# A change to a kernel

A Trainium2 kernel in raw Bass for eight cores. Each change is traced through the code before it is run; then its result is given, and at the end why.

## The inputs

From the reference program:

~~~python
D_MODEL = 1024
BATCH = 8
SEQ = 4096
DEPTH = 2
D_MIX = D_MODEL
D_A = D_MIX // 2
D_B = D_MIX - D_A
CHUNK = 128
H_A = 4
HD_A = D_A // H_A
H_B = 4
HD_B = D_B // H_B
CONV_W = 31
D_FF = 4 * D_MODEL
IN_COLS = 2 * D_A + 2 * D_B
EPS = 1e-6
def setup_inputs(seed: int = 0) -> dict:
    key = jax.random.key(seed)
    ks = jax.random.split(key, 20)
    f32 = jnp.float32
    nrm = lambda k, shape, scale: jax.random.normal(k, shape, f32) * scale
    return {
        "x": jax.random.normal(ks[0], (BATCH, SEQ, D_MODEL), f32),
        "norm1_g": 1.0 + nrm(ks[1], (DEPTH, D_MODEL), 0.05),
        "w_in": nrm(ks[2], (DEPTH, D_MODEL, IN_COLS), D_MODEL ** -0.5),
        "sgu_ln_g": 1.0 + nrm(ks[3], (DEPTH, D_A), 0.05),
        "sgu_ln_b": nrm(ks[4], (DEPTH, D_A), 0.02),
        "sgu_w": nrm(ks[5], (DEPTH, H_A, CHUNK, CHUNK), CHUNK ** -0.5),
        "sgu_b": 1.0 + nrm(ks[6], (DEPTH, H_A, CHUNK), 0.1),
        "conv_w": nrm(ks[7], (DEPTH, CONV_W, D_B), CONV_W ** -0.5),
        "conv_b": nrm(ks[8], (DEPTH, D_B), 0.02),
        "conv_ln_g": 1.0 + nrm(ks[9], (DEPTH, D_B), 0.05),
        "conv_ln_b": nrm(ks[10], (DEPTH, D_B), 0.02),
        "w_out": nrm(ks[11], (DEPTH, D_MIX, D_MODEL), D_MIX ** -0.5),
        "norm2_g": 1.0 + nrm(ks[12], (DEPTH, D_MODEL), 0.05),
        "w_ff1": nrm(ks[13], (DEPTH, D_MODEL, D_FF), D_MODEL ** -0.5),
        "w_ff2": nrm(ks[14], (DEPTH, D_FF, D_MODEL), D_FF ** -0.5),
        "final_g": 1.0 + nrm(ks[15], (D_MODEL,), 0.05),
    }
~~~

## The kernel

This version passes the check below. Parts that the changes do not touch are left out, as marked.

~~~python
import numpy as np
from contextlib import ExitStack
import concourse.bass as bass
import concourse.mybir as mybir
from concourse.bass_utils import run_bass_kernel_spmd
F32 = mybir.dt.float32
BF16 = mybir.dt.bfloat16
AF = mybir.ActivationFunctionType
ALU = mybir.AluOpType
AX = mybir.AxisListType
D = 1024
T = 4096
NL = 2
TP = 2048
NPAIR = T // TP
NSTEP = NPAIR * NL
NT = TP // 512
DFF = 4096
EPS = 1e-6
NSLOT = 5
NREQ = 40
KW = 31
PH = 8
CH = 16
GA = 128 // CH
NM = TP // PH
NQ = (KW - 1 + PH - 1) // PH + 1
HALO = NQ - 1
NS = NQ * PH
O_G1, O_G2, O_GF, O_SLG, O_SLB, O_CB, O_CG, O_CBE = 0, 16, 32, 40, 48, 56, 120, 184
NPV = 248
T_WS, T_BIAS = 0, 1024
NPT = 2048
NTAP = 64 * NS
class Events:
    def __init__(self, nc, stack, noted, strict):
        self.nc, self.stack, self.noted, self.strict = nc, stack, noted, strict
        self.sems, self.count = {}, {}
    def sem(self, name):
        if name not in self.sems:
            self.sems[name] = self.stack.enter_context(self.nc.semaphore("s_" + name))
        return self.sems[name]
    def up(self, name, *key, by=1):
        self.count[name] = self.count.get(name, 0) + by
        self.noted[(name,) + key] = self.count[name]
        return self.sem(name), by
    def at(self, name, *key):
        v = self.noted[(name,) + key] if self.strict else self.noted.get((name,) + key, 1)
        return self.sem(name), v
class Engine:
    def __init__(self, e):
        self.e, self.seen = e, {}
    def wait_ge(self, sem, value):
        if self.seen.get(sem.name, 0) < value:
            self.e.wait_ge(sem, value)
            self.seen[sem.name] = value
def build_pass(noted, place, strict):
    nc = bass.Bass("TRN2", target_bir_lowering=False)
    xT = nc.dram_tensor("xT", [D, T], F32, kind="ExternalInput").ap()
    w_in = nc.dram_tensor("w_in", [2 * D, 2048], F32, kind="ExternalInput").ap()
    w_out = nc.dram_tensor("w_out", [2 * D, D], F32, kind="ExternalInput").ap()
    w_ff1 = nc.dram_tensor("w_ff1", [2 * D, DFF], F32, kind="ExternalInput").ap()
    w_ff2 = nc.dram_tensor("w_ff2", [2 * DFF, D], F32, kind="ExternalInput").ap()
    pv_d = nc.dram_tensor("pv", [128, NPV], F32, kind="ExternalInput").ap()
    pt_d = nc.dram_tensor("pt", [128, NPT], F32, kind="ExternalInput").ap()
    tp_d = nc.dram_tensor("tp", [128, NTAP], F32, kind="ExternalInput").ap()
    outT = nc.dram_tensor("outT", [D, T], F32, kind="ExternalOutput").ap()
    xsd = nc.dram_tensor("xsd", [D, TP], F32, kind="Internal").ap()
    tapd = nc.dram_tensor("tapd", [8, 128, 5120], BF16, kind="Internal").ap()
    wmd = nc.dram_tensor("wmd", [128, 1024], BF16, kind="Internal").ap()
    spd = nc.dram_tensor("spd", [4, 128, TP], BF16, kind="Internal").ap()
    gad = nc.dram_tensor("gad", [4, 128, TP], BF16, kind="Internal").ap()
    st = ExitStack()
    sb = lambda name, shape, dt: st.enter_context(nc.sbuf_tensor(name, shape, dt))
    XR = sb("X", [128, 3, 8, 512], F32)
    H = sb("H", [128, 8, TP], BF16)
    U = sb("U", [128, 4, TP], BF16)
    VF = sb("VF", [128, 16, 512], BF16)
    GPC = sb("GP", [128, 4, GA, HALO + NM], BF16)
    W = sb("W", [128, NSLOT, 8, 512], BF16)
    RT = sb("RT", [128, 4, 512], F32)
    NSD = sb("NSD", [128, 2, 512], F32)
    SQN = sb("SQN", [128, 8, 512], BF16)
    TAIL = sb("TAIL", [128, 2, 4, GA, HALO], BF16)
    PV = sb("PV", [128, NPV], F32)
    TAPS = sb("TAPS", [128, 64, NS], BF16)
    MASK = sb("MASK", [128, CH], BF16)
    WM = sb("WM", [128, 8, 128], BF16)
    ADD = sb("ADD", [128, 8, 128], F32)
    ONESB = sb("ONESB", [128, 128], BF16)
    ONESJ = sb("ONESJ", [128, 128], BF16)
    NEGJ = sb("NEGJ", [128, 128], BF16)
    CBS = sb("CBS", [128, 8], F32)
    CBC = sb("CBC", [128, 64], F32)
    ST = sb("ST", [128, 16, 6], F32)
    MV = sb("MV", [128, 16, 2], F32)
    SDV = sb("SDV", [128, 16], F32)
    RV = sb("RV", [128, 16], F32)
    EPSC = sb("EPSC", [128, 1], F32)
    PSA = st.enter_context(nc.psum_tensor("ps", [128, 4096], F32))
    ev = Events(nc, st, noted, strict)
    up, at = ev.up, ev.at
    def bank(b, n=1):
        return PSA[:, b * 512:(b + n) * 512]
    tsl = lambda t: slice(t * 512, (t + 1) * 512)
    pvc = lambda off, i: PV[:, off + i: off + i + 1]
    VN = VF
    Fb = VF[:].rearrange("p (t h) c -> p t h c", t=2)
    VF_f32 = VF[:].rearrange("p a b -> p (a b)").bitcast(F32)
    PT = VF_f32[:, 0:NPT]
    NJF = VF_f32[:, NPT:NPT + 128]
    WMN = VF[:].rearrange("p a b -> p (a b)")[:, 2 * NPT + 256:2 * NPT + 256 + 1024]
    RTB = RT[:].rearrange("p a b -> p (a b)").bitcast(BF16)
    ug = lambda t, h: RTB[:, ((4 * t + h) % 8) * 512:((4 * t + h) % 8 + 1) * 512]
    GV = SQN[:].rearrange("p a b -> p (a b)").bitcast(F32)
    def gv(n):
        return RT[:, n % 4, :] if n // 4 % 2 == 0 else GV[:, (n % 4) * 512:(n % 4 + 1) * 512]
    cview = lambda gi: GPC[:, gi, :, :].rearrange("p a m -> p (a m)")[:, 0:TP]
    chunked = lambda ap: ap.rearrange("p (n j c) -> p n j c", j=PH, n=4)
    def phased(ap, t):
        return ap.rearrange("p (j n c) -> p n j c", j=PH, c=16)[:, 4 * t:4 * t + 4, :, :]
    even = lambda s: 1 - s % 2
    xs = lambda s, t: (even(s), 1 - even(s), 2, even(s))[t]
# ... lines 124 to 132 left out
    def relu_no(s, q, t, hc):
        return (((s * 2 + t // 2) * 4 + q) * 2 + t % 2) * 8 + hc
    def gate_order(s):
        if s == 0:
            return ([(t, gi) for t in range(2) for gi in range(4)] + [(2, 0), (2, 1), (2, 2), (3, 0), (3, 1), (3, 2)],
                    [(2, 3), (3, 3)], [])
        return ([(0, 0), (1, 0), (2, 0), (0, 1), (1, 1), (2, 1), (3, 0), (3, 1), (0, 2), (1, 2), (2, 2)],
                [(3, 2), (0, 3), (1, 3)], [(2, 3), (3, 3)])
# ... lines 141 to 143 left out
    slot = lambda r: r % NSLOT
    R_VAL, R_GATE, R_V, R_U = 0, 1, 2, 3
    r_wo = lambda t, og: (4 if t < 2 else 22) + og
    r_w1 = lambda t, q, k: (6 if t < 2 else 24) + 4 * q + k
    r_w2 = lambda t, q, k: (8 if t < 2 else 26) + 4 * q + k
    def slot_left(s, r):
        if r < 4:
            return (("ps_val", s, *gates(s)[-1]), ("ps_gate", s, *gates(s)[-1]), ("ps_v", s, 15), ("ps_u", s, 3, 3))[r]
        b, k = divmod(r - 4, 18)
        t = 2 * b + 1
        if k < 2:
            return ("ps_wo", s, t, 4 * k + 3)
        q, k = divmod(k - 2, 4)
        return ("ps_ff1", s, q, t, 4 * k + 3) if k < 2 else ("ps_ff2", s, q, t, 4 * (k - 2) + 3)
    def slot_free(s, r):
        g = NREQ * s + r - NSLOT
        return slot_left(*divmod(g, NREQ)) if g >= 0 else None
    def norm_x(kind, s, t, dc):
        if kind == "n2":
            return ("xo", s, t, dc)
        if kind == "nf":
            return ("xf", s, 3, t, dc)
        if s % 2 == 1:
            return ("xf", s - 1, 3, t, dc)
        return ("xl%d_%d" % (t, dc),) if s == 0 else ("nl%d" % (dc // 4), s, t)
    def norm_in(kind, s, t, dc):
        if kind == "n1":
            k = xs(s - 1, t) if s % 2 == 1 else xfirst(s, t)
        else:
            k = xs(s, t)
        return XR[:, k, dc, :]
    def sq_buf(kind, s, dc):
        if kind == "n1" and s == 0:
            return SQN[:, dc, :]
        if dc < 6:
            return GV[:, (0, 1, 2, 1, 2, 1)[dc] * 512:][:, 0:512]
        return SQN[:, 4 if dc == 6 else 7, :]
    norm_left = lambda kind, s, t: ("fin", s, t, 7) if kind == "nf" else ("h", kind, s, t, 7)
    carried = lambda s, t: ("n1", s + 1, t) if s % 2 == 0 else ("nf", s, t)
    last_before_v = lambda s: ("nf", s - 1, 3) if s == 2 else ("n1", s, 3)
    def tensor_program():
        pe = Engine(nc.tensor)
        mm = nc.tensor.matmul
        emptied_by = {}
        turn = {"banks": [0], "i": 0}
        used = []
        norms = []
        def banks(*bs):
            turn["banks"], turn["i"] = bs, 0
        def low_banks():
            banks(*[b for b in range(4) if b not in used], *[b for b in used if b < 4])
        def take(ps_event, emptied, b=None):
            if b is None:
                b = turn["banks"][turn["i"] % len(turn["banks"])]
                turn["i"] += 1
            if b in emptied_by:
                pe.wait_ge(*at(*emptied_by[b]))
            emptied_by[b] = emptied
            if b in used:
                used.remove(b)
            used.append(b)
            place[ps_event] = b
            return b
        def norm_sum(kind, s, t):
            place["norm_no", kind, s, t] = len(norms)
            place["norm", len(norms)] = (kind, s, t)
            norms.append((kind, s, t))
            b = take(("ps_ss", kind, s, t), ("ln", kind, s, t))
            if kind == "n1" and s == 0:
                for dc in range(8):
                    pe.wait_ge(*at("sq", kind, s, t, dc))
                    ins = mm(bank(b), lhsT=ONESB[:], rhs=SQN[:, dc, :], start=(dc == 0), stop=(dc == 7))
            else:
                pe.wait_ge(*at("sq_sum", kind, s, t, 5))
                mm(bank(b), lhsT=ONESB[:], rhs=SQN[:, 6, :], start=True, stop=False)
                for dc in (6, 7):
                    pe.wait_ge(*at("sq", kind, s, t, dc))
                    ins = mm(bank(b), lhsT=ONESB[:], rhs=sq_buf(kind, s, dc), start=False, stop=(dc == 7))
            ins.then_inc(*up("ps_ss", kind, s, t))
        def weight_ready(s, r, quarter=None):
            if s == 0 and r < 2:
                pe.wait_ge(*at("wq%d_%d" % (r, quarter // 2)))
            else:
                pe.wait_ge(*at("w%d" % slot(r), s, r))
        def glu(s, t, gi):
            for nm, r, done in (("ps_gate", R_GATE, ("sig", s, t, gi)), ("ps_val", R_VAL, ("glu", s, t, gi))):
                b = take((nm, s, t, gi), done)
                weight_ready(s, r, gi)
                for dc in range(8):
                    pe.wait_ge(*at("h", "n1", s, t, dc))
                    ins = mm(bank(b), lhsT=W[:, slot(r), dc, gi * 128:(gi + 1) * 128], rhs=H[:, dc, tsl(t)],
                             start=(dc == 0), stop=(dc == 7))
                ins.then_inc(*up(nm, s, t, gi))
        def conv(s, gi):
            for k in range(4):
                take(("ps_conv", s, gi, k), ("cev", s, gi, 2 * k + 1), 4 + k)
            pe.wait_ge(*at("gp_in%d" % gi, s))
            pe.wait_ge(*at("gp_halo", s))
            taps = taps_of(s, gi)
            for a in range(GA):
                if s < 2:
                    pe.wait_ge(*at("tap_dve" if (s, gi) == (0, 0) else "tap_pool", s, gi, a // 4))
                else:
                    pe.wait_ge(*at("tl%d" % gi, s))
                o = bank(4 + a // 2)[:, (a % 2) * NM:(a % 2 + 1) * NM]
                for q in range(NQ):
                    ins = mm(o, lhsT=taps[:, (a * NQ + q) * 128:(a * NQ + q + 1) * 128], rhs=GPC[:, gi, a, HALO - q:HALO - q + NM],
                             start=(q == 0), stop=(q == NQ - 1))
            ins.then_inc(*up("ps_conv", s, gi))
        def center(s, gi):
            b = take(("ps_mean", s, gi), ("mean", s, gi))
            pe.wait_ge(*at("cs", s, gi))
            mm(bank(b)[:, 0:NM], lhsT=NEGJ[:], rhs=cs_of(s, gi), start=True, stop=True).then_inc(*up("ps_mean", s, gi))
        def var(s, gi):
            b = take(("ps_var", s, gi), ("cln", s, gi))
            pe.wait_ge(*at("csq", s, gi))
            for a in range(GA):
                ins = mm(bank(b)[:, 0:NM], lhsT=ONESJ[:], rhs=csq_of(s, gi)[:, a * NM:(a + 1) * NM], start=(a == 0), stop=(a == GA - 1))
            ins.then_inc(*up("ps_var", s, gi))
        def v(s, n):
            b = take(("ps_v", s, n), ("gv", s, n))
            weight_ready(s, R_V)
            for dc in range(8):
                pe.wait_ge(*at("h", "n1", s, n // 4, dc))
                ins = mm(bank(b), lhsT=H[:, dc, n * 128:(n + 1) * 128], rhs=W[:, slot(R_V), dc, :], start=(dc == 0), stop=(dc == 7))
            ins.then_inc(*up("ps_v", s, n))
        def u(s, t, h):
            b = take(("ps_u", s, t, h), ("u", s, t, h))
            weight_ready(s, R_U)
            for dc in range(8):
                ins = mm(bank(b), lhsT=W[:, slot(R_U), dc, h * 128:(h + 1) * 128], rhs=H[:, dc, tsl(t)],
                         start=(dc == 0), stop=(dc == 7))
            ins.then_inc(*up("ps_u", s, t, h))
        def sgu(s, h, cg):
            b = take(("ps_sgu", s, h, cg), ("sgb", s, h, cg))
            pe.wait_ge(*at("wm"))
            for i in range(4):
                pe.wait_ge(*at("vn", s, cg * 4 + i))
                ins = mm(bank(b)[:, i * 128:(i + 1) * 128], lhsT=VN[:, cg * 4 + i, h * 128:(h + 1) * 128],
                         rhs=WM[:, (s % 2) * 4 + h, :], start=True, stop=True)
            ins.then_inc(*up("ps_sgu", s, h, cg))
        def wout(s, t, dco, b, kcs, first=True, last=True):
            r = r_wo(t, dco // 4)
            weight_ready(s, r)
            for kc in kcs:
                if kc < 4:
                    pe.wait_ge(*at("mix_a", s, t, kc))
                    rhs = U[:, kc, tsl(t)]
                else:
                    pe.wait_ge(*at("gt_in%d" % (kc - 4), s))
                    rhs = phased(cview(kc - 4), t)
                ins = mm(bank(b), lhsT=W[:, slot(r), kc, (dco % 4) * 128:(dco % 4 + 1) * 128], rhs=rhs,
                         start=(first and kc == kcs[0]), stop=(last and kc == kcs[-1]))
            if last:
                ins.then_inc(*up("ps_wo", s, t, dco))
        def ff1(s, q, t, hc):
            r = r_w1(t, q, hc // 4)
            b = take(("ps_ff1", s, q, t, hc), ("f", s, q, t, hc))
            weight_ready(s, r)
            for dc in range(8):
                pe.wait_ge(*at("h", "n2", s, t, dc))
                ins = mm(bank(b), lhsT=W[:, slot(r), dc, (hc % 4) * 128:(hc % 4 + 1) * 128], rhs=H[:, dc, tsl(t)],
                         start=(dc == 0), stop=(dc == 7))
            ins.then_inc(*up("ps_ff1", s, q, t, hc))
        def ff2(s, q, t, dco):
            r = r_w2(t, q, dco // 4)
            b = take(("ps_ff2", s, q, t, dco), ("xf", s, q, t, dco))
            weight_ready(s, r)
            for hc in range(8):
                pe.wait_ge(*at("f", s, q, t, hc))
                ins = mm(bank(b), lhsT=W[:, slot(r), hc, (dco % 4) * 128:(dco % 4 + 1) * 128], rhs=Fb[:, t % 2, hc, :],
                         start=(hc == 0), stop=(hc == 7))
            ins.then_inc(*up("ps_ff2", s, q, t, dco))
        banks(0, 1, 2, 3, 4, 5, 6, 7)
        pe.wait_ge(*at("const", "onesb"))
        norm_sum("n1", 0, 0)
        for s in range(NSTEP):
            first, second, third = gate_order(s)
            for i, (t, gi) in enumerate(first):
                if i == len(first) - 3:
                    low_banks()
                glu(s, t, gi)
                if s == 0 and i in first_sums:
                    norm_sum("n1", 0, first_sums[i])
                if s > 0 and i == 0:
                    norm_sum(*carried(s - 1, 3))
            if s == 0:
                pe.wait_ge(*at("const", "cbs"))
                b = take(("ps_cb",), ("const", "cbc"))
                mm(bank(b)[:, 0:8], lhsT=NJF, rhs=CBS[:], start=True, stop=True).then_inc(*up("ps_cb"))
            conv(s, 0)
            for i, (t, gi) in enumerate(second):
# ... lines 336 to 350 left out
            if s == 0:
                pe.wait_ge(*at("wm"))
                for l in range(2):
                    b = take(("ps_ws", l), ("const", "add%d" % l))
                    mm(bank(b), lhsT=ONESB[:], rhs=WM[:, l * 4:l * 4 + 4, :].rearrange("p a t -> p (a t)"),
                       start=True, stop=True).then_inc(*up("ps_ws", l))
            for n in range(4, 12):
                v(s, n)
# ... lines 359 to 376 left out
            for blk in range(2):
# ... lines 378 to 406 left out
                    for dco in range(8):
                        ff2(s, q, tb, dco)
                        if s == 1 and blk == 1 and dco == 0:
                            norm_sum("n1", 2, q)
                for hc in range(8):
                    ff1(s, 3, ta, hc)
                for dco in range(8):
                    ff2(s, 3, ta, dco)
                for hc in range(8):
                    ff1(s, 3, tb, hc)
                    if hc == 1:
                        norm_sum(*carried(s, ta))
                for dco in range(8):
                    ff2(s, 3, tb, dco)
                    if s == 1 and blk == 1 and dco == 5:
                        norm_sum("n1", 2, 3)
        norm_sum("nf", NSTEP - 1, 3)
    def vector_program():
        dve = Engine(nc.vector)
        vec = nc.vector
        def h_op(kind, s, t, dc):
            dve.wait_ge(*at("rstd", kind, s, t))
            dve.wait_ge(*at(*norm_x(kind, s, t, dc)))
            out, x, ns = H[:, dc, tsl(t)], norm_in(kind, s, t, dc), NSD[:, place["norm_no", kind, s, t] % 2, :]
            if kind == "n2":
                dve.wait_ge(*at("ps_v", s, 4 * t + 3))
                dve.wait_ge(*at("ps_u", s, t, 3))
            elif s > 0:
                dve.wait_ge(*at("ps_ff1", s - 1, 3, t, 7))
            vec.scalar_tensor_tensor(out=out, in0=x, scalar=pvc(O_G1 if kind == "n1" else O_G2, (s % 2) * 8 + dc), in1=ns,
                                     op0=ALU.mult, op1=ALU.mult).then_inc(*up("h", kind, s, t, dc))
        def final_op(s, t, dc):
            dve.wait_ge(*at("rstd", "nf", s, t))
            dve.wait_ge(*at("xf", s, 3, t, dc))
            no = place["norm_no", "nf", s, t]
            x = norm_in("nf", s, t, dc)
            vec.scalar_tensor_tensor(out=x, in0=x, scalar=pvc(O_GF, dc), in1=NSD[:, no % 2, :],
                                     op0=ALU.mult, op1=ALU.mult).then_inc(*up("fin", s, t, dc))
        def carry_op(s, t, dc):
            if s % 2 == 0:
                h_op("n1", s + 1, t, dc)
            else:
                final_op(s, t, dc)
        def glu(s, t, gi):
            dve.wait_ge(*at("sig", s, t, gi))
            dve.wait_ge(*at("ps_val", s, t, gi))
            if s > 0:
                dve.wait_ge(*at("ps_wo", s - 1, 3, 7))
            vec.tensor_tensor(out=phased(U[:, gi, :], t), in0=chunked(bank(place["ps_val", s, t, gi])),
                              in1=chunked(RT[:, gate_no(s, t, gi) % 4, :]), op=ALU.mult).then_inc(*up("glu", s, t, gi))
        def halo(s):
            if s > 0:
                dve.wait_ge(*at("ps_wo", s - 1, 3, 7))
            out = GPC[:, :, :, 0:HALO]
            if s < 2:
                ins = vec.memset(out, 0.0)
            else:
                dve.wait_ge(*at("tail", s - 2, 3))
                ins = vec.tensor_copy(out=out, in_=TAIL[:, s % 2])
            ins.then_inc(*up("gp_halo", s))
        def reduce(s, gi):
            dve.wait_ge(*at("ps_conv", s, gi))
            if gi >= 2:
                dve.wait_ge(*at("ps_mean", s, gi - 2))
            vec.tensor_reduce(out=cs_of(s, gi), in_=bank(4, 4).rearrange("p (a m) -> p m a", a=GA), op=ALU.add,
                              axis=AX.X).then_inc(*up("cs", s, gi))
            if s < 2:
                dve.wait_ge(*at("gp_in%d" % gi, s))
                vec.tensor_copy(out=TAIL[:, s % 2, gi], in_=GPC[:, gi, :, NM:NM + HALO]).then_inc(*up("tail", s, gi))
        def evac(s, gi):
            dve.wait_ge(*at("mean", s, gi))
# ... lines 478 to 493 left out
        def norm_c(s, gi):
            c3 = cc(gi).rearrange("p (a m) -> p a m", a=GA)
            dve.wait_ge(*at("crs", s, gi))
            dve.wait_ge(*at("csq", s, gi))
            vec.tensor_tensor(out=c3, in0=c3, in1=mean_of(s, gi).unsqueeze(1).to_broadcast([128, GA, NM]), op=ALU.mult
                              ).then_inc(*up("cn", s, gi))
        def v_stat(s, n):
            dve.wait_ge(*at("gv", s, n))
            vec.bn_stats(out=ST[:, n, :], in_=gv(n)).then_inc(*up("st", s, n))
            dve.wait_ge(*at("st", s, n))
            if s > 0:
                dve.wait_ge(*at("sdv", s - 1, n // 4))
            vec.bn_aggr(out=MV[:, n, :], in_=ST[:, n, :]).then_inc(*up("mv", s, n))
        def v_norm(s, n):
            dve.wait_ge(*at("rv", s, n // 4))
            if s > 0:
                dve.wait_ge(*at("ps_ff2", s - 1, 3, 3, 7))
            else:
                dve.wait_ge(*at("const", "add1"))
                dve.wait_ge(*at("wm_out"))
            vec.tensor_scalar(out=VN[:, n, :], in0=gv(n), scalar1=MV[:, n, 0:1], scalar2=RV[:, n:n + 1],
                              op0=ALU.subtract, op1=ALU.mult).then_inc(*up("vn", s, n))
        def sgu(s, h, cg):
            lh = (s % 2) * 4 + h
            dve.wait_ge(*at("ps_sgu", s, h, cg))
            dve.wait_ge(*at("sp_out%d" % h, s))
            vec.scalar_tensor_tensor(
                out=U[:, h, tsl(cg)].rearrange("p (i c) -> p i c", i=4),
                in0=bank(place["ps_sgu", s, h, cg]).rearrange("p (i c) -> p i c", i=4), scalar=pvc(O_SLG, lh),
                in1=ADD[:, lh, :].unsqueeze(1).to_broadcast([128, 4, 128]),
                op0=ALU.mult, op1=ALU.add).then_inc(*up("sgb", s, h, cg))
        def mix(s, t, h):
            dve.wait_ge(*at("u", s, t, h))
            dve.wait_ge(*at("sgb", s, h, t))
            a = U[:, h, tsl(t)]
            vec.tensor_tensor(out=a, in0=a, in1=ug(t, h), op=ALU.mult).then_inc(*up("mix_a", s, t, h))
        def tap_build(s):
            if s == 0:
                dve.wait_ge(*at("h", "n1", 0, 1, 7))
            dve.wait_ge(*at("taps"))
            dve.wait_ge(*at("mask"))
            for k in range(2):
                emit_taps(vec, s, 0, k).then_inc(*up("tap_dve", s, 0, k))
        def wout(s, t, dco):
            dve.wait_ge(*at("ps_wo", s, t, dco))
            dve.wait_ge(*at("rl%d_%d" % (t, dco // 4), s))
            x = XR[:, xs(s, t), dco, :]
            vec.tensor_tensor(out=x, in0=bank(place["ps_wo", s, t, dco]), in1=x, op=ALU.add).then_inc(*up("xo", s, t, dco))
        def ff1(s, q, t, hc):
            dve.wait_ge(*at("relu", s, q, t, hc))
            if q > 0:
                dve.wait_ge(*at("ps_ff2", s, q - 1, t, 7))
            elif t >= 2:
                dve.wait_ge(*at("ps_ff2", s, 3, t - 2, 7))
            else:
                dve.wait_ge(*at("ps_sgu", s, 3, 3))
            vec.tensor_tensor(out=Fb[:, t % 2, hc, :], in0=bank(place["ps_ff1", s, q, t, hc]), in1=RT[:, relu_no(s, q, t, hc) % 4, :],
                              op=ALU.mult).then_inc(*up("f", s, q, t, hc))
        def ff2(s, q, t, dco):
            dve.wait_ge(*at("ps_ff2", s, q, t, dco))
            if q > 0:
                dve.wait_ge(*at("xf", s, q - 1, t, dco))
            else:
                dve.wait_ge(*at("sq", "n2", s, t, dco))
                dve.wait_ge(*at("xo", s, t, dco))
            x = XR[:, xs(s, t), dco, :]
            vec.tensor_tensor(out=x, in0=bank(place["ps_ff2", s, q, t, dco]), in1=x, op=ALU.add).then_inc(*up("xf", s, q, t, dco))
# ... lines 561 to 563 left out
        for dc in range(8):
            h_op("n1", 0, 0, dc)
        for s in range(NSTEP):
# ... lines 567 to 650 left out
            for blk in range(2):
# ... lines 652 to 675 left out
                            h_op("n1", 2, q, dco)
                for hc in range(8):
                    ff1(s, 3, ta, hc)
                for dco in range(8):
                    ff2(s, 3, ta, dco)
                    if s == 1 and blk == 1:
                        h_op("n1", 2, 2, dco)
                for hc in range(8):
                    ff1(s, 3, tb, hc)
                    if 2 <= hc < 6:
                        carry_op(s, ta, 2 * hc - 4)
                        carry_op(s, ta, 2 * hc - 3)
                for dco in range(8):
                    ff2(s, 3, tb, dco)
        for dc in range(8):
            final_op(NSTEP - 1, 3, dc)
    def scalar_program():
        act = Engine(nc.scalar)
        activation = nc.scalar.activation
        def sq(kind, s, t, dc):
            act.wait_ge(*at(*norm_x(kind, s, t, dc)))
            no = place["norm_no", kind, s, t]
            if no > 0:
                act.wait_ge(*at("ps_ss", *place["norm", no - 1]))
            if kind == "n2" and t == 0:
                act.wait_ge(*at("vn", s, 15))
            if (kind, s) != ("n1", 0) and dc >= 3:
                act.wait_ge(*at("sq_sum", kind, s, t, min(dc, 6) - 2))
            activation(out=sq_buf(kind, s, dc), in_=norm_in(kind, s, t, dc), func=AF.Square).then_inc(*up("sq", kind, s, t, dc))
        def rstd(kind, s, t):
            no = place["norm_no", kind, s, t]
            ns = NSD[:, no % 2, :]
            act.wait_ge(*at("ps_ss", kind, s, t))
            if no > 1:
                act.wait_ge(*at(*norm_left(*place["norm", no - 2])))
            activation(out=ns, in_=bank(place["ps_ss", kind, s, t]), func=AF.Ln, bias=EPSC[:], scale=1.0 / D
                       ).then_inc(*up("ln", kind, s, t))
            act.wait_ge(*at("ln", kind, s, t))
            activation(out=ns, in_=ns, func=AF.Exp, scale=-0.5).then_inc(*up("rstd", kind, s, t))
        def squares(kind, s, t):
            for dc in range(8):
                sq(kind, s, t, dc)
        def sigmoid(s, t, gi):
            i = gate_no(s, t, gi)
            act.wait_ge(*at("ps_gate", s, t, gi))
            if i >= 4:
                act.wait_ge(*at("glu", s, *gates(s)[i - 4]))
            elif s > 0:
                act.wait_ge(*at("f", s - 1, 3, 3, 7))
            activation(out=RT[:, i % 4, :], in_=bank(place["ps_gate", s, t, gi]), func=AF.Sigmoid
                       ).then_inc(*up("sig", s, t, gi))
        def mean(s, gi):
            act.wait_ge(*at("ps_mean", s, gi))
            if gi >= 2:
                act.wait_ge(*at("cn", s, gi - 2))
            activation(out=mean_of(s, gi), in_=bank(place["ps_mean", s, gi])[:, 0:NM], func=AF.Identity
                       ).then_inc(*up("mean", s, gi))
        def square(s, gi):
            act.wait_ge(*at("cev", s, gi, GA - 1))
            if gi >= 2:
                act.wait_ge(*at("ps_var", s, gi - 2))
            activation(out=csq_of(s, gi), in_=cc(gi), func=AF.Square).then_inc(*up("csq", s, gi))
        def var_ln(s, gi):
            act.wait_ge(*at("ps_var", s, gi))
            activation(out=mean_of(s, gi), in_=bank(place["ps_var", s, gi])[:, 0:NM], func=AF.Ln, bias=EPSC[:], scale=1.0 / 128.0
                       ).then_inc(*up("cln", s, gi))
        def var_exp(s, gi):
            act.wait_ge(*at("cln", s, gi))
            activation(out=mean_of(s, gi), in_=mean_of(s, gi), func=AF.Exp, scale=-0.5).then_inc(*up("crs", s, gi))
        def v_ln(s, g):
            ts = slice(4 * g, 4 * g + 4)
            act.wait_ge(*at("mv", s, 4 * g + 3))
            activation(out=SDV[:, ts], in_=MV[:, ts, 1], func=AF.Ln, bias=EPSC[:], scale=1.0).then_inc(*up("sdv", s, g))
        def v_exp(s, g):
            ts = slice(4 * g, 4 * g + 4)
            act.wait_ge(*at("sdv", s, g))
            if s > 0:
                act.wait_ge(*at("vn", s - 1, 4 * g + 3))
            activation(out=RV[:, ts], in_=SDV[:, ts], func=AF.Exp, scale=-0.5).then_inc(*up("rv", s, g))
        def silu(s, gi):
            act.wait_ge(*at("cn", s, gi))
# ... lines 757 to 764 left out
        def v(s, n):
            act.wait_ge(*at("ps_v", s, n))
            if n >= 8:
                act.wait_ge(*at("vn", s, n - 8))
            elif n >= 4:
                act.wait_ge(*at("ps_ss", *last_before_v(s)))
            else:
                act.wait_ge(*at("glu", s, *gates(s)[-1]))
            activation(out=gv(n), in_=bank(place["ps_v", s, n]), func=AF.Gelu).then_inc(*up("gv", s, n))
        def u(s, t, h):
            act.wait_ge(*at("ps_u", s, t, h))
            if t < 2:
                act.wait_ge(*at("vn", s, 11))
            else:
                act.wait_ge(*at("mix_a", s, t - 2, h))
            activation(out=ug(t, h), in_=bank(place["ps_u", s, t, h]), func=AF.Gelu).then_inc(*up("u", s, t, h))
# ... lines 781 to 795 left out
        for s in range(NSTEP):
# ... lines 797 to 862 left out
            for blk in range(2):
# ... lines 864 to 877 left out
                        squares("n1", 2, q)
                        rstd("n1", 2, q)
                for hc in range(8):
                    relu(s, 3, ta, hc)
                squares(*carried(s, ta))
                for hc in range(8):
                    relu(s, 3, tb, hc)
                    if hc == 1:
                        rstd(*carried(s, ta))
                if s == 1 and blk == 1:
                    squares("n1", 2, 3)
                    rstd("n1", 2, 3)
                squares(*carried(s, tb))
        rstd("nf", NSTEP - 1, 3)
    def emit_taps(engine, s, gi, k):
        lg = ((s % 2) * 4 + gi) * GA
        return engine.tensor_tensor(
            out=taps_of(s, gi)[:, k * 2560:(k + 1) * 2560].rearrange("p (q c j) -> p q c j", c=CH, j=PH),
            in0=TAPS[:, lg + 4 * k:lg + 4 * k + 4, :].rearrange("p a (q j) -> p (a q) j", j=PH).unsqueeze(2).to_broadcast([128, 20, CH, PH]),
            in1=MASK[:].unsqueeze(1).unsqueeze(3).to_broadcast([128, 20, CH, PH]), op=ALU.mult)
    def gpsimd_program():
        pool = Engine(nc.gpsimd)
        gp = nc.gpsimd
        def fill(s, r):
            l, free = s % 2, slot_free(s, r)
            if r < 4:
                cg = {0: 2, 1: 3, 2: 1, 3: 0}[r]
                src = w_in[l * D:(l + 1) * D, cg * 512:(cg + 1) * 512]
            else:
                k = (r - 4) % 18
                if k < 2:
                    src = w_out[l * D:(l + 1) * D, k * 512:(k + 1) * 512]
                else:
                    q, k = divmod(k - 2, 4)
                    if k < 2:
                        src = w_ff1[l * D:(l + 1) * D, q * 1024 + k * 512:q * 1024 + (k + 1) * 512]
                    else:
                        src = w_ff2[l * DFF + q * 1024:l * DFF + (q + 1) * 1024, (k - 2) * 512:(k - 1) * 512]
            if free:
                pool.wait_ge(*at(*free))
            gp.dma_start(out=W[:, slot(r), :, :], in_=src.rearrange("(kc p) c -> p kc c", p=128)
                         ).then_inc(*up("w%d" % slot(r), s, r, by=16))
        def fill_halves():
            for q in range(2):
                for r, cg in ((1, 3), (0, 2)):
                    src = w_in[0:D, cg * 512 + q * 256:cg * 512 + (q + 1) * 256].rearrange("(kc p) c -> p kc c", p=128)
                    gp.dma_start(out=W[:, r, :, q * 256:(q + 1) * 256], in_=src).then_inc(*up("wq%d_%d" % (r, q), by=16))
        def add_squares(kind, s, t):
            acc = GV[:, 0:512]
            for dc in range(1, 6):
                pool.wait_ge(*at("sq", kind, s, t, dc))
                if dc > 1:
                    pool.wait_ge(*at("sq_sum", kind, s, t, dc - 1))
                gp.tensor_tensor(out=acc if dc < 5 else SQN[:, 6, :], in0=acc, in1=sq_buf(kind, s, dc), op=ALU.add
                                 ).then_inc(*up("sq_sum", kind, s, t, dc))
        def tap_build(s, gi):
            if gi >= 2:
                pool.wait_ge(*at("ps_conv", s, gi - 2))
                pool.wait_ge(*at("tap_kept%d" % (gi - 2), s))
            elif s == 0:
                pool.wait_ge(*at("h", "n1", 0, 3, 7))
            else:
                for hf in range(2):
                    pool.wait_ge(*at("xs%d_%d" % ((1, 3)[gi], hf), 0))
                pool.wait_ge(*at("h", "n1", 1, (1, 3)[gi], 7))
            pool.wait_ge(*at("taps"))
            pool.wait_ge(*at("mask"))
            for k in range(2):
                emit_taps(gp, s, gi, k).then_inc(*up("tap_pool", s, gi, k))
        fill_halves()
        gp.memset(MASK[:], 1.0).then_inc(*up("mask0", 0))
        pool.wait_ge(*at("mask0", 0))
        gp.affine_select(out=MASK[:], in_=MASK[:], pattern=[[-PH, CH]], compare_op=ALU.is_ge, fill=0.0, base=0,
                         channel_multiplier=1).then_inc(*up("mask0", 1))
        pool.wait_ge(*at("mask0", 1))
        gp.affine_select(out=MASK[:], in_=MASK[:], pattern=[[PH, CH]], compare_op=ALU.is_ge, fill=0.0, base=PH - 1,
                         channel_multiplier=-1).then_inc(*up("mask"))
        pool.wait_ge(*at("xl1_7"))
        gp.dma_start(out=TAPS[:].rearrange("p a s -> p (a s)"), in_=tp_d).then_inc(*up("taps", by=16))
        gp.memset(ONESJ[:], 0.0).then_inc(*up("onesj", 0))
        for k in range(CH):
            pool.wait_ge(*at("onesj", k))
            oj = ONESJ[:].rearrange("p (c j) -> p c j", j=PH)
            gp.affine_select(out=oj, in_=oj, pattern=[[0, CH], [-1, PH]], compare_op=ALU.not_equal, fill=1.0, base=-PH * k,
                             channel_multiplier=1).then_inc(*up("onesj", k + 1))
        pool.wait_ge(*at("xl2_7"))
        fill(0, R_V)
        pool.wait_ge(*at("xl3_7"))
        fill(0, R_U)
        fill(0, 4)
        pool.wait_ge(*at("pt"))
        ws = PT[:, T_WS:T_WS + 1024].rearrange("p (a j m) -> p a j m", a=8, j=PH)
        gp.affine_select(out=WMN.rearrange("p (a j m) -> p a j m", a=8, j=PH), in_=ws, pattern=[[0, 8], [1, PH], [PH, 16]],
# ... lines 971 to 983 left out
                        add_squares("n2", freed, ta)
                    if left == r_wo(tb, 1):
                        add_squares("n2", freed, tb)
                    if left == r_w1(tb, 3, 0):
                        add_squares(*carried(freed, ta))
                    if left == r_w2(tb, 3, 1):
                        add_squares(*carried(freed, tb))
                    for q in range(4):
                        if freed == 1 and tb == 3 and left == r_w2(tb, q, 0):
                            add_squares("n1", 2, q)
                fill(s, r)
        add_squares("nf", NSTEP - 1, 2)
        add_squares("nf", NSTEP - 1, 3)
    def sync_program():
        sp = Engine(nc.sync)
        dma = nc.sync.dma_start
        by_dc = lambda ap: ap.rearrange("(dc p) t -> p dc t", p=128)
        def x_cols(s, t):
            return slice((s // 2) * TP + t * 512, (s // 2) * TP + (t + 1) * 512)
        def x_first(t):
            for dc in range(8):
                if t == 3:
                    sp.wait_ge(*at("h", "n1", 0, 0, dc))
                dma(out=XR[:, xfirst(0, t), dc, :], in_=xT[dc * 128:(dc + 1) * 128, x_cols(0, t)]
                    ).then_inc(*up("xl%d_%d" % (t, dc), by=16))
        def x_next(t):
            for hf in range(2):
                sp.wait_ge(*(at("out1_%d" % hf, 1) if t == 0 else at("h", "n1", 2, t - 1, 4 * hf + 3)))
                dma(out=XR[:, 1, 4 * hf:4 * hf + 4, :], in_=by_dc(xT)[:, 4 * hf:4 * hf + 4, x_cols(2, t)]
                    ).then_inc(*up("nl%d" % hf, 2, t, by=16))
        def x_residual(s, t):
            src = by_dc(xT)[:, :, x_cols(s, t)] if s % 2 == 0 else by_dc(xsd)[:, :, tsl(t)]
            if t < 2:
                sp.wait_ge(*at("cn", s, 2 + t))
                if s < 2:
                    sp.wait_ge(*at("tap_kept%d" % (2 + t), s))
            elif t == 2:
                sp.wait_ge(*at("silu", s, 2))
                sp.wait_ge(*at("silu", s, 3))
            elif s % 2 == 0:
                sp.wait_ge(*at("h", "n1", s + 1, 0, 7))
            for hf in range(2):
                if t == 3:
                    sp.wait_ge(*at("xs0_%d" % hf if s % 2 == 0 else "out0_%d" % hf, s))
                dma(out=XR[:, xs(s, t), 4 * hf:4 * hf + 4, :], in_=src[:, 4 * hf:4 * hf + 4, :]
                    ).then_inc(*up("rl%d_%d" % (t, hf), s, by=16))
        def x_keep(s, t):
            for hf in range(2):
                sp.wait_ge(*at("xf", s, 3, t, 4 * hf + 3))
                dma(out=by_dc(xsd)[:, 4 * hf:4 * hf + 4, tsl(t)], in_=XR[:, xs(s, t), 4 * hf:4 * hf + 4, :]
                    ).then_inc(*up("xs%d_%d" % (t, hf), s, by=16))
        def store(s, t):
            for hf in range(2):
                sp.wait_ge(*at("fin", s, t, 4 * hf + 3))
                dma(out=by_dc(outT)[:, 4 * hf:4 * hf + 4, x_cols(s, t)], in_=XR[:, xs(s, t), 4 * hf:4 * hf + 4, :]
                    ).then_inc(*up("out%d_%d" % (t, hf), s, by=16))
        def spread_out(s, gi):
            sp.wait_ge(*at("glu", s, 3, gi))
            if s > 0:
                sp.wait_ge(*at("gp_in%d" % gi, s - 1))
            dma(out=spd[gi], in_=U[:, gi, :]).then_inc(*up("sp_out%d" % gi, s, by=16))
        def by_partition(t):
            return t.rearrange("(a c) (j m) -> (c j) a m", a=GA, j=PH)
        def spread_in(s, gi):
            sp.wait_ge(*at("sp_out%d" % gi, s))
            if s > 0:
                sp.wait_ge(*at("ps_wo", s - 1, 3, 7))
            dma(out=GPC[:, gi, :, HALO:HALO + NM], in_=by_partition(spd[gi])).then_inc(*up("gp_in%d" % gi, s, by=16))
        def gather_out(s, gi):
            sp.wait_ge(*at("silu", s, gi))
            if s > 0:
                sp.wait_ge(*at("gt_in%d" % gi, s - 1))
            dma(out=by_partition(gad[gi]), in_=GPC[:, gi, :, HALO:HALO + NM]).then_inc(*up("gt_out%d" % gi, s, by=16))
        def gather_in(s, gi):
            sp.wait_ge(*at("gt_out%d" % gi, s))
            dma(out=cview(gi), in_=gad[gi]).then_inc(*up("gt_in%d" % gi, s, by=16))
        def tap_keep(s, gi):
            if s < 2:
                for k in range(2):
                    sp.wait_ge(*at("tap_dve" if (s, gi) == (0, 0) else "tap_pool", s, gi, k))
                dma(out=tapd[s * 4 + gi], in_=taps_of(s, gi)).then_inc(*up("tap_kept%d" % gi, s, by=16))
# ... lines 1065 to 1080 left out
        dma(out=PV[:], in_=pv_d).then_inc(*up("pv", by=16))
# ... lines 1082 to 1087 left out
        x_first(3)
        dma(out=PT, in_=pt_d).then_inc(*up("pt", by=16))
        sp.wait_ge(*at("wmn"))
        dma(out=wmd, in_=WMN).then_inc(*up("wm_out", by=16))
        sp.wait_ge(*at("wm_out"))
        for j in range(PH):
            dma(out=WM[16 * j:16 * j + 16].rearrange("p a t -> p (a t)"), in_=wmd.rearrange("(m j) c -> j m c", j=PH)[j]
                ).then_inc(*up("wm", by=16))
        for s in range(NSTEP):
            l = s % 2
# ... lines 1098 to 1131 left out
                x_keep(s, 1)
                if s == 2:
                    tap_load(3, 0)
                x_keep(s, 2)
            else:
                store(s, 0)
                x_residual(s, 3)
                store(s, 1)
                if s == 1:
                    for t in range(4):
                        x_next(t)
                store(s, 2)
        store(NSTEP - 1, 3)
        for s in (1, 3):
            for t in range(4):
                for hf in range(2):
                    sp.wait_ge(*at("out%d_%d" % (t, hf), s))
    with nc.allow_low_precision(reason="sums of eight f32 values, rounded once to the matmul's bf16"):
        tensor_program()
        vector_program()
        scalar_program()
        gpsimd_program()
        sync_program()
    st.close()
    return nc, st
def build_program():
    noted, place = {}, {}
    build_pass(noted, place, False)
    return build_pass(noted, place, True)
def prep_shared(inp):
# ... lines 1162 to 1168 left out
    def per_channel(a):
        return np.repeat(f(a).reshape(64, CH).T, PH, axis=0)
# ... lines 1171 to 1173 left out
    def position(a):
        return np.ascontiguousarray(a.reshape(a.shape[:-1] + (16, PH)).swapaxes(-1, -2)).reshape(a.shape)
# ... lines 1176 to 1191 left out
_CACHE = {}
def kernel(**inputs):
    x = np.asarray(inputs["x"], dtype=np.float32)
    B = x.shape[0]
# ... lines 1196 to 1211 left out
~~~

## The check

Each version is built for the chip and then run in the instruction-level simulator with its race detector on. The run must end, and the outputs must be finite and agree with the reference within bounds. A version can fail by a data race, a semaphore race, a deadlock, NaN or inf, wrong values, a read of memory that it has not written, or a refusal by the build. The simulator fills memory that was never written with NaN and refuses most reads of bytes that still belong to an earlier tile.

## Change 1, to the kernel above

~~~diff
--- before.py
+++ after.py
@@ -175,9 +175,13 @@
     def sq_buf(kind, s, dc):
         if kind == "n1" and s == 0:
             return SQN[:, dc, :]
-        if dc < 6:
-            return GV[:, (0, 1, 2, 1, 2, 1)[dc] * 512:][:, 0:512]
-        return SQN[:, 4 if dc == 6 else 7, :]
+        if dc < 7:
+            return GV[:, (0, 1, 2, 1, 2, 1, 2)[dc] * 512:][:, 0:512]
+        return SQN[:, 7, :]
+    LAST = NSTEP - 1
+    hsl = lambda hf: slice(hf * 256, (hf + 1) * 256)
+    last_x = lambda dc, hf: XR[:, xs(LAST, 3), dc, hsl(hf)]
+    last_ps = lambda hf, dc: bank(place["ps_ff2", "last", hf, dc // 2 * 2])[:, hsl(dc % 2)]
     norm_left = lambda kind, s, t: ("fin", s, t, 7) if kind == "nf" else ("h", kind, s, t, 7)
     carried = lambda s, t: ("n1", s + 1, t) if s % 2 == 0 else ("nf", s, t)
     last_before_v = lambda s: ("nf", s - 1, 3) if s == 2 else ("n1", s, 3)
@@ -214,11 +218,10 @@
                     pe.wait_ge(*at("sq", kind, s, t, dc))
                     ins = mm(bank(b), lhsT=ONESB[:], rhs=SQN[:, dc, :], start=(dc == 0), stop=(dc == 7))
             else:
-                pe.wait_ge(*at("sq_sum", kind, s, t, 5))
+                pe.wait_ge(*at("sq_sum", kind, s, t, 6))
                 mm(bank(b), lhsT=ONESB[:], rhs=SQN[:, 6, :], start=True, stop=False)
-                for dc in (6, 7):
-                    pe.wait_ge(*at("sq", kind, s, t, dc))
-                    ins = mm(bank(b), lhsT=ONESB[:], rhs=sq_buf(kind, s, dc), start=False, stop=(dc == 7))
+                pe.wait_ge(*at("sq", kind, s, t, 7))
+                ins = mm(bank(b), lhsT=ONESB[:], rhs=SQN[:, 7, :], start=False, stop=True)
             ins.then_inc(*up("ps_ss", kind, s, t))
         def weight_ready(s, r, quarter=None):
             if s == 0 and r < 2:
@@ -314,6 +317,23 @@
                 ins = mm(bank(b), lhsT=W[:, slot(r), hc, (dco % 4) * 128:(dco % 4 + 1) * 128], rhs=Fb[:, t % 2, hc, :],
                          start=(hc == 0), stop=(hc == 7))
             ins.then_inc(*up("ps_ff2", s, q, t, dco))
+        def last_half(hf, dco):
+            if dco % 2 == 0:
+                take(("ps_ff2", "last", hf, dco), ("xf", "last", hf, dco + 1))
+            r = r_w2(3, 3, dco // 4)
+            weight_ready(LAST, r)
+            for hc in range(8):
+                pe.wait_ge(*at("f", LAST, 3, 3, hc))
+                ins = mm(last_ps(hf, dco), lhsT=W[:, slot(r), hc, (dco % 4) * 128:(dco % 4 + 1) * 128], rhs=Fb[:, 1, hc, hsl(hf)],
+                         start=(hc == 0), stop=(hc == 7))
+            ins.then_inc(*up("ps_ff2", "last", hf, dco))
+        def last_sum(hf):
+            b = take(("ps_ss", "last", hf), ("ln", "last", hf))
+            o = bank(b)[:, 0:256]
+            pe.wait_ge(*at("sq_sum", "last", hf, 6))
+            mm(o, lhsT=ONESB[:], rhs=SQN[:, 6, hsl(hf)], start=True, stop=False)
+            pe.wait_ge(*at("sq", "last", hf, 7))
+            mm(o, lhsT=ONESB[:], rhs=SQN[:, 7, hsl(hf)], start=False, stop=True).then_inc(*up("ps_ss", "last", hf))
         banks(0, 1, 2, 3, 4, 5, 6, 7)
         pe.wait_ge(*at("const", "onesb"))
         norm_sum("n1", 0, 0)
@@ -416,11 +436,20 @@
                     ff1(s, 3, tb, hc)
                     if hc == 1:
                         norm_sum(*carried(s, ta))
+                if s == LAST and blk == 1:
+                    continue
                 for dco in range(8):
                     ff2(s, 3, tb, dco)
                     if s == 1 and blk == 1 and dco == 5:
                         norm_sum("n1", 2, 3)
-        norm_sum("nf", NSTEP - 1, 3)
+        place["norm_no", "nf", LAST, 3] = len(norms)
+        for dco in range(8):
+            last_half(0, dco)
+        for dco in range(8):
+            last_half(1, dco)
+            if dco == 2:
+                last_sum(0)
+        last_sum(1)
     def vector_program():
         dve = Engine(nc.vector)
         vec = nc.vector
@@ -442,6 +471,17 @@
             x = norm_in("nf", s, t, dc)
             vec.scalar_tensor_tensor(out=x, in0=x, scalar=pvc(O_GF, dc), in1=NSD[:, no % 2, :],
                                      op0=ALU.mult, op1=ALU.mult).then_inc(*up("fin", s, t, dc))
+        def last_half(hf, dco):
+            dve.wait_ge(*at("ps_ff2", "last", hf, dco))
+            dve.wait_ge(*at("xf", LAST, 2, 3, dco))
+            x = last_x(dco, hf)
+            vec.tensor_tensor(out=x, in0=last_ps(hf, dco), in1=x, op=ALU.add).then_inc(*up("xf", "last", hf, dco))
+        def last_final(hf, dc):
+            dve.wait_ge(*at("rstd", "last", hf))
+            dve.wait_ge(*at("xf", "last", hf, dc))
+            x = last_x(dc, hf)
+            vec.scalar_tensor_tensor(out=x, in0=x, scalar=pvc(O_GF, dc), in1=NSD[:, place["norm_no", "nf", LAST, 3] % 2, hsl(hf)],
+                                     op0=ALU.mult, op1=ALU.mult).then_inc(*up("fin", "last", hf, dc))
         def carry_op(s, t, dc):
             if s % 2 == 0:
                 h_op("n1", s + 1, t, dc)
@@ -685,10 +725,20 @@
                     if 2 <= hc < 6:
                         carry_op(s, ta, 2 * hc - 4)
                         carry_op(s, ta, 2 * hc - 3)
+                if s == LAST and blk == 1:
+                    continue
                 for dco in range(8):
                     ff2(s, 3, tb, dco)
+        for dco in range(8):
+            last_half(0, dco)
+        for dco in range(8):
+            last_half(1, dco)
+            if dco >= 3:
+                last_final(0, dco - 3)
+        for dc in range(5, 8):
+            last_final(0, dc)
         for dc in range(8):
-            final_op(NSTEP - 1, 3, dc)
+            last_final(1, dc)
     def scalar_program():
         act = Engine(nc.scalar)
         activation = nc.scalar.activation
@@ -699,8 +749,8 @@
                 act.wait_ge(*at("ps_ss", *place["norm", no - 1]))
             if kind == "n2" and t == 0:
                 act.wait_ge(*at("vn", s, 15))
-            if (kind, s) != ("n1", 0) and dc >= 3:
-                act.wait_ge(*at("sq_sum", kind, s, t, min(dc, 6) - 2))
+            if (kind, s) != ("n1", 0) and 3 <= dc < 7:
+                act.wait_ge(*at("sq_sum", kind, s, t, dc - 2))
             activation(out=sq_buf(kind, s, dc), in_=norm_in(kind, s, t, dc), func=AF.Square).then_inc(*up("sq", kind, s, t, dc))
         def rstd(kind, s, t):
             no = place["norm_no", kind, s, t]
@@ -712,6 +762,20 @@
                        ).then_inc(*up("ln", kind, s, t))
             act.wait_ge(*at("ln", kind, s, t))
             activation(out=ns, in_=ns, func=AF.Exp, scale=-0.5).then_inc(*up("rstd", kind, s, t))
+        def sq_last(hf, dc):
+            act.wait_ge(*at("xf", "last", hf, dc))
+            act.wait_ge(*at("ps_ss", "nf", LAST, 2))
+            if 3 <= dc < 7:
+                act.wait_ge(*at("sq_sum", "last", hf, dc - 2))
+            activation(out=sq_buf("nf", LAST, dc)[:, hsl(hf)], in_=last_x(dc, hf), func=AF.Square).then_inc(*up("sq", "last", hf, dc))
+        def rstd_last(hf):
+            ns = NSD[:, place["norm_no", "nf", LAST, 3] % 2, hsl(hf)]
+            act.wait_ge(*at("ps_ss", "last", hf))
+            act.wait_ge(*at(*norm_left(*place["norm", place["norm_no", "nf", LAST, 3] - 2])))
+            activation(out=ns, in_=bank(place["ps_ss", "last", hf])[:, 0:256], func=AF.Ln, bias=EPSC[:], scale=1.0 / D
+                       ).then_inc(*up("ln", "last", hf))
+            act.wait_ge(*at("ln", "last", hf))
+            activation(out=ns, in_=ns, func=AF.Exp, scale=-0.5).then_inc(*up("rstd", "last", hf))
         def squares(kind, s, t):
             for dc in range(8):
                 sq(kind, s, t, dc)
@@ -887,8 +951,15 @@
                 if s == 1 and blk == 1:
                     squares("n1", 2, 3)
                     rstd("n1", 2, 3)
-                squares(*carried(s, tb))
-        rstd("nf", NSTEP - 1, 3)
+                if s < LAST or blk == 0:
+                    squares(*carried(s, tb))
+        for dc in range(8):
+            sq_last(0, dc)
+        for dc in range(8):
+            sq_last(1, dc)
+            if dc == 2:
+                rstd_last(0)
+        rstd_last(1)
     def emit_taps(engine, s, gi, k):
         lg = ((s % 2) * 4 + gi) * GA
         return engine.tensor_tensor(
@@ -924,11 +995,11 @@
                     gp.dma_start(out=W[:, r, :, q * 256:(q + 1) * 256], in_=src).then_inc(*up("wq%d_%d" % (r, q), by=16))
         def add_squares(kind, s, t):
             acc = GV[:, 0:512]
-            for dc in range(1, 6):
+            for dc in range(1, 7):
                 pool.wait_ge(*at("sq", kind, s, t, dc))
                 if dc > 1:
                     pool.wait_ge(*at("sq_sum", kind, s, t, dc - 1))
-                gp.tensor_tensor(out=acc if dc < 5 else SQN[:, 6, :], in0=acc, in1=sq_buf(kind, s, dc), op=ALU.add
+                gp.tensor_tensor(out=acc if dc < 6 else SQN[:, 6, :], in0=acc, in1=sq_buf(kind, s, dc), op=ALU.add
                                  ).then_inc(*up("sq_sum", kind, s, t, dc))
         def tap_build(s, gi):
             if gi >= 2:
@@ -993,7 +1064,14 @@
                             add_squares("n1", 2, q)
                 fill(s, r)
         add_squares("nf", NSTEP - 1, 2)
-        add_squares("nf", NSTEP - 1, 3)
+        for hf in range(2):
+            acc = GV[:, hsl(hf)]
+            for dc in range(1, 7):
+                pool.wait_ge(*at("sq", "last", hf, dc))
+                if dc > 1:
+                    pool.wait_ge(*at("sq_sum", "last", hf, dc - 1))
+                gp.tensor_tensor(out=acc if dc < 6 else SQN[:, 6, hsl(hf)], in0=acc, in1=sq_buf("nf", LAST, dc)[:, hsl(hf)], op=ALU.add
+                                 ).then_inc(*up("sq_sum", "last", hf, dc))
     def sync_program():
         sp = Engine(nc.sync)
         dma = nc.sync.dma_start
@@ -1141,11 +1219,17 @@
                     for t in range(4):
                         x_next(t)
                 store(s, 2)
-        store(NSTEP - 1, 3)
+        for hf in range(2):
+            for k in range(4):
+                sp.wait_ge(*at("fin", "last", hf, 2 * k + 1))
+                t0 = (LAST // 2) * TP + 3 * 512 + hf * 256
+                dma(out=by_dc(outT)[:, 2 * k:2 * k + 2, t0:t0 + 256], in_=XR[:, xs(LAST, 3), 2 * k:2 * k + 2, hsl(hf)]
+                    ).then_inc(*up("out3_0", LAST, hf, k, by=16))
         for s in (1, 3):
-            for t in range(4):
+            for t in range(4 if s == 1 else 3):
                 for hf in range(2):
                     sp.wait_ge(*at("out%d_%d" % (t, hf), s))
+        sp.wait_ge(*at("out3_0", LAST, 1, 3))
     with nc.allow_low_precision(reason="sums of eight f32 values, rounded once to the matmul's bf16"):
         tensor_program()
         vector_program()
~~~

### Trace

1. Hunks, in order.
 - `sq_buf`: dc 6 moves from `SQN[:, 4]` to GV third 2. New helpers are `LAST` = 3, `hsl`, `last_x` and `last_ps`; the last puts two 256-column results into one PSUM bank.
 - PE `norm_sum`: now two matmuls, waiting for `sq_sum` 6 and `sq` 7.
 - PE `last_half` and `last_sum`: new PSUM takes, sems `ps_ff2` and `ps_ss`.
 - PE tail: skips `ff2(3,3,3,*)` and the last `norm_sum`.
 - DVE `last_half` and `last_final`: sems `xf` and `fin`, buffers XR slot 0 and NSD halves.
 - ACT: `sq` wait range, `sq_last`, `rstd_last`.
 - Pool: `add_squares` to dc 6, then a tail loop over halves.
 - SP: eight stores on `out3_0`, and the closing waits.

2. `sq_buf` and aliases. GV is SQN seen as f32: third 0 is SQN rows 0-1, third 1 rows 2-3, third 2 rows 4-5. Rows 6 and 7 stay for the folded sum and dc 7. The buffers are 0,1,2,1,2,1,2. dc 3 waits `sq_sum` 1, dc 4 waits 2, dc 5 waits 3 and dc 6 waits 4, each being the add that read that buffer last. Can dc 7, which lost its wait, overwrite a live row 7? Between norms its former reader is the previous norm's matmul, and `act.wait_ge(*at("ps_ss", *place["norm", no - 1]))` covers it; for `n2` with t = 0 it is `v_norm(s, 15)` through `gv(15)`, and `act.wait_ge(*at("vn", s, 15))` covers that.

3. The Pool sum. For dc = 1..6 the accumulator is GV third 0, and at dc 6 the output is `SQN[:, 6, :]`, disjoint from both inputs. The old reader of row 6 is the previous `ps_ss`, or for `n2` with t = 0 `v_norm(s, 15)`; Pool's wait for this norm's `sq` follows ACT's wait on it. Each add waits for the add before. PE waits `sq_sum` 6, the write of row 6. Eight squares are summed: 0..6 by Pool, 7 by PE.

4. Does waiting for dc 6 block Pool ahead of a fill that PE needs? For `left == r_w2(tb, 3, 1)`, dc 5 and dc 6 both come from `dco // 4 == 1`, so they use the same loaded slot. The `r_wo(tb, 1)` case is alike. For `r_w1(tb, 3, 0)` the `ta` results use w2 request r+3, already issued when the fill for r+5 is reached. No new cycle arises from these.

5. Removed events. `("ps_ff2",3,3,3,7)`, `("fin",3,3,7)` and `("xf",3,3,3,dc)` no longer exist. `slot_free` reaches g = 40*3+39-5 = 154, which is (3,34), a q = 2 request, so the missing ones are never looked up. `add_squares(*carried(3, 3))` would need left = 39, beyond 34. `h_op` for s > 0 uses `ps_ff1`, which remains. The closing waits drop t = 3 of s = 3. No printed lookup fails.

6. Norm numbering. `place["norm_no","nf",3,3] = len(norms)` is set before DVE and ACT are emitted. The entry two back is `("nf",3,1)`, so `rstd_last` waits for its `fin` 7 before reusing that NSD buffer. Its halves are disjoint columns.

7. PE `last_half(0, dco)`. At dco 0, `take` picks some bank B and waits for its former reader. Eight matmuls write columns 0-255 of B, and `ins.then_inc(*up("ps_ff2", "last", hf, dco))` fires. At dco 1 `if dco % 2 == 0` is false, so there is no `take` and no wait on DVE. `last_ps` uses `dco // 2 * 2` = 0, the same B, columns 256-511. `weight_ready` and the `f` waits were already met at dco 0. PE therefore goes straight on.

8. DVE at the same moment: `dve.wait_ge(*at("ps_ff2", "last", hf, dco))` for dco 0 is met as soon as the first half is complete; `xf` of q = 2 is long past. It then reads `last_ps(hf, dco)`, columns 0-255 of B. Does anything make this read wait for PE's second half, or the second half wait for the read? The DVE wait names dco 0, not dco 1. The `take` event `("xf", "last", hf, dco + 1)` guards only the next user of B. Nothing orders the two.

9. Addresses differ, 0-255 against 256-511, so bytes do not race. The Trainium skill's PSUM page states that two engines in one bank and quadrant collide even at disjoint columns, and that hardware does not arbitrate. All 128 partitions are used on both sides, so the quadrants coincide. The second group's start also clears written bits over the whole bank; the first group is finished, so its data survives.

10. Overlap in time. Eight matmuls of 256 columns warm take about 8 × 109 = 870 ns by the TensorE page's gap formula. The DVE read of 256 f32 from PSUM is of the order of 400 ns. DVE has finished `ff1(3,3,3,7)`, since PE's dco 0 needed `f` 7, so it is idle and starts while PE writes dco 1. The other pairs of hf 0 behave alike, and in hf 1 nothing orders the two either. Other printed whole-bank producers, such as `sgu` and `conv`, increment only after the last matmul of the bank.

11. Tail waits for deadlock. `last_sum(0)` comes after PE's `last_half(1, 2)` and needs `sq` last 0 7, from `xf` last 0 7, which DVE emits before any hf 1 work. ACT's `rstd_last(0)` follows `sq_last(1, 2)`, needing `xf` last 1 2, which DVE does before `last_final(0, 0)` at dco 3. The chain moves. A bank reused by the rotation waits on earlier `f`, `xf` or `ln`, all reachable.

12. XR hazards. `last_final` overwrites `last_x` after `rstd`, which follows `ps_ss`, itself after `sq` 7 and `sq_sum` 6, so all squares have been read. Stores wait `fin` 2k+1 and DVE raises `fin` in order.

13. Semaphore `out3_0`. s = 1 gives 16, the eight stores bring it to 16 + 128 = 144, and the final wait asks for the full 144, which only all eight can meet. The closing wait for 16 (s = 1) sits after the issue of the eight; whether the earlier store is already known complete depends on lines left out. `wm` similarly gathers eight DMAs on one sem before a wait for the total. This is a smaller doubt.

14. Weighing. The tail arithmetic, the buffer rotation and the waits hold. The one fault on printed lines is that PE writes one half of a bank while DVE reads the other, with nothing ordering them, on every pair. It would be met at `last_half(0, 1)` beside DVE's `last_half(0, 0)`. The forecast is a PSUM bank conflict; the remaining uncertainty is whether the check judges by bank or by bytes.

Verdict before the run: it fails with a data race (chance of passing: 33 in 100).

### Result

The version failed with a data race.

~~~text
PsumBankConflict: PSUM bank conflict (core 0): DVE READ(ps) and the earlier PE WRITE(ps) both use PSUM bank 7, partitions 0-31, and nothing orders them: the earlier instruction is PE instruction #12361 and engine DVE is only synchronized with PE instructions through #12353.
Prior Instruction I-14699 :  PE Matmult out=[dt.float32@ps_set+3840:[[4096, 128], [1, 256]]] in=[dt.bfloat16@VF_set+7680:[[8192, 128], [1, 256]], dt.bfloat16@W_set+16000:[[20480, 128], [1, 128]]] start_tensor_calc=False stop_tensor_calc=True tile_size=(128, 128) tile_position=(0, 0)  update:S[s_ps_ff2]++1
Current Instruction I-19448 : DVE TensorTensor out=[dt.float32@X_set:[[12288, 128], [1, 256]]] in=[dt.float32@ps_set+3584:[[4096, 128], [1, 256]], dt.float32@X_set:[[12288, 128], [1, 256]]] op=AluOpType.add  update:S[s_xf]++1
~~~

## Trying a fix

Step 8 found it: DVE reads columns 0-255 of bank 7 (ps+3584), knowing PE only through #12353, while #12361, eight matmuls later, writes 256-511 (ps+3840). The read must follow the pair's odd half; waiting in DVE `last_half` covers every pair.

~~~diff
--- before.py
+++ after.py
@@ -473,5 +473,5 @@
                                      op0=ALU.mult, op1=ALU.mult).then_inc(*up("fin", s, t, dc))
         def last_half(hf, dco):
-            dve.wait_ge(*at("ps_ff2", "last", hf, dco))
+            dve.wait_ge(*at("ps_ff2", "last", hf, dco // 2 * 2 + 1))
             dve.wait_ge(*at("xf", LAST, 2, 3, dco))
             x = last_x(dco, hf)
~~~

Both reads of a bank now follow its last matmul, and `take` holds the next user until both are done. The later wait could close a cycle at `last_half(1, 2)`, whose partner follows `last_sum(0)`. That sum needs only squares of half 0, and DVE has finished half 0's adds by then, so the chain moves. A fault hidden behind the first remains possible, the `out3_0` counts being the main doubt. Chance of passing: 88 in 100.

The patched version passed the check.

With the missing order supplied, the check found no second fault behind the first; the patched version was not run on a chip. It cures the fault for all eight pairs. It gives up the overlap of DVE's even add with PE's odd group in one bank. The forecast leaves out that `last_sum(0)` also needs a free bank from `take`. No other printed place needs the mend.

## Why change 1 failed

The deciding rule is the PSUM page's: two engines are kept apart by bank and quadrant, not by bytes. In the passing kernel each `ff2` result had its own `take` and its own bank, so the wait for a result's own `ps_ff2` was also a wait for the last matmul in that bank. By the PSUM page, where the two accesses overlap in time a chip raises `PSUM_COLLISION` (status 1004) and the reader mostly gets wrong data.

The trace in hindsight. Steps 7 to 9 decided it: no `take` at odd dco, a DVE wait naming the even dco only, and collision by bank and quadrant.

Step 6 is false in "The entry two back is `("nf",3,1)`". Pool sums that norm at left = 21 (`r_w2(1, 3, 1)`), before `("n2",3,3)` at left = 23 (`r_wo(3, 1)`) and `("nf",3,2)` in its tail, and each norm's squares wait for the `ps_ss` of the norm before. The printed order thus puts `("n2",3,3)` two back, and `rstd_last` waits for its `h` 7. The buffer is still guarded, so the verdict does not change.

Step 13's count is right: `out3_0` gains 16 in s = 1 and 8 × 16 = 128 from the eight stores, 144 in all.

The result settles step 14's doubt: the checker judges by bank. The patched version keeps the `out3_0` lines as the change wrote them, so step 13's doubt was no failure there.

To carry over. When a change packs two matmul groups into one PSUM bank, check that something orders the first group's reader against the second group's matmuls: either the reader waits for the bank's last matmul, or the second group waits for the reader. Disjoint columns in one bank and quadrant do not keep two engines apart.
